# A change to a kernel

A Trainium2 kernel in raw Bass. Each change is traced through the code before it is run; then its result is given, and at the end why.

## The inputs

From the reference program:

~~~python
D_MODEL = 1024
BATCH = 1
SEQ = 512
DEPTH = 2
GRID_W = 64
CTX_LEN = 256
HEAD_DIM = 64
N_HEADS_TOTAL = D_MODEL // HEAD_DIM
A_HEADS = N_HEADS_TOTAL // 2
A_KV_HEADS = A_HEADS // 4
A_REP = A_HEADS // A_KV_HEADS
B_HEADS = N_HEADS_TOTAL // 4
C_HEADS = N_HEADS_TOTAL // 4
DIFF_DIM = HEAD_DIM // 2
WIN_H_MAX = 8
WIN_W = 16
Q_BLOCK = 128
FFN_DIM = ((8 * D_MODEL // 3 + 127) // 128) * 128
ROPE_THETA = 10000.0
EPS = 1e-6
IN_SIZES = (A_HEADS * HEAD_DIM, A_KV_HEADS * HEAD_DIM, A_KV_HEADS * HEAD_DIM,
            B_HEADS * HEAD_DIM, B_HEADS * HEAD_DIM, B_HEADS * HEAD_DIM,
            C_HEADS * HEAD_DIM, C_HEADS * HEAD_DIM, C_HEADS * HEAD_DIM)
IN_COLS = A_HEADS * HEAD_DIM + 2 * A_KV_HEADS * HEAD_DIM + 3 * B_HEADS * HEAD_DIM + 3 * C_HEADS * HEAD_DIM
CHUNK = 64
QBLOCK = 128
MIX_WIDTH = D_MODEL
CONV_WIDTH = MIX_WIDTH // 4
CONV_K = 3
ATT_WIDTH = (MIX_WIDTH - CONV_WIDTH) // 2
DSA_HEADS = ATT_WIDTH // HEAD_DIM
ROPE_DIM = HEAD_DIM // 4
def setup_inputs(seed=0):
    out = dict(first_inputs(seed))
    for name, value in second_inputs(seed + 1).items():
        if name != "x":
            out[name + "_2"] = value
    return out
def setup_inputs(seed=0):
    import zlib
    import numpy as np
    out = dict(_drawn_inputs(seed))
    spreads = {}
    factors = {'b_ada': 3.048,
     'g_norm1': 8.0,
     'gq_a': 8.0,
     'gk_a': 8.0,
     'gq_b': 8.0,
     'gk_b': 8.0,
     'rpb_b': 8.0,
     'gq_c': 8.0,
     'gk_c': 8.0,
     'lambda_q1': 8.0,
     'lambda_k1': 8.0,
     'lambda_q2': 8.0,
     'lambda_k2': 6.825,
     'g_subln': 21.672,
     'g_norm2': 8.0,
     'conv_b': 8.0,
     'rel_bias_2': 3.241}
    for name, (base, spread) in spreads.items():
        noise = np.random.default_rng([zlib.crc32(name.encode()), seed]).standard_normal(out[name].shape)
        drawn = base * np.exp(spread * noise) if base else spread * noise
        out[name] = __import__('jax').numpy.asarray(drawn.astype(out[name].dtype))
    for name, factor in factors.items():
        out[name] = (out[name] * factor).astype(out[name].dtype)
    return out
~~~

## The kernel

This version passes the check below. Parts that the changes do not touch are left out, as marked.

~~~python
import math
from contextlib import ExitStack
import numpy as np
import concourse.bass as bass
from concourse import mybir
F32 = mybir.dt.float32
F32R = mybir.dt.float32r
I32 = mybir.dt.int32
ALU = mybir.AluOpType
ACT = mybir.ActivationFunctionType
AX = mybir.AxisListType
P = 128
D = 1024
KT = D // P
SEQ = 512
CTX = 256
MEM = 256
DEPTH = 2
# ... lines 19 to 23 left out
FT = FFN // P
# ... lines 25 to 35 left out
AHEAD = 2
# ... lines 37 to 45 left out
def constant_arrays():
# ... lines 47 to 51 left out
    pair = np.zeros((P, P), np.float32)
# ... lines 53 to 87 left out
def weight_chunks():
    chunks, ids = [], {}
    def add(key, name, layer, k0, nk, pieces):
        ids.setdefault(key, []).append(len(chunks))
        chunks.append((name, layer, k0, nk, pieces))
# ... lines 93 to 100 left out
                add(("qkv", s, l), "w_in", l, 0, KT, tile["pieces"])
# ... lines 102 to 114 left out
    for l in range(DEPTH):
        for tile in mixer_tiles():
            add(("mix_in", l), "w_in_2", l, 0, KT, tile["pieces"])
# ... lines 118 to 125 left out
        for step in ffn_steps(GROUPS_2, 1):
            if step[0] == "up":
                _, g, j, _ = step
                add(("ff", l), "w_ff1_2", l, 0, KT, cols((GROUPS_2[g][0] + j) * P))
            else:
                _, g, n = step
# ... lines 132 to 137 stand in the diff
    l = key[2]
# ... lines 139 to 148 stand in the diff
GROUPS_1 = [(0, 8), (8, 8), (16, 6)]
GROUPS_2 = [(0, 8), (8, 8), (16, 8), (24, 8)]
def ffn_steps(groups, parts):
    steps = []
    for g in range(len(groups) + 1):
        if g < len(groups):
            steps += [("up", g, j, part) for j in range(groups[g][1]) for part in range(parts)]
# ... lines 156 to 174 left out
        tiles.append(dict(kind="v", col=n * P, pieces=[(0, P, c)]))
# ... lines 176 to 182 left out
    before = [m for m in range(j) if m % 2 == j % 2 and ("blk" in tiles[m] or is_value(tiles[m]))]
# ... lines 184 to 186 left out
    t.append(dict(kind="qk", slot=6, rope=2, scale=1.0, pieces=[(32 * j, 32, 1536) for j in range(4)]))
    t.append(dict(kind="dv", pieces=[(0, 64, 1216), (64, 64, 1568)]))
    t += [dict(kind="qk", slot=m, rope=0, scale=0.125, pieces=[(0, P, 768 + P * m)]) for m in range(3)]
    t.append(dict(kind="qk", slot=3, rope=0, scale=1.0, pieces=[(0, 64, 1152), (64, 64, 1152)]))
# ... lines 191 to 195 left out
CHUNKS, IDS = weight_chunks()
INDEX_STEPS = [(t, h) for t in (3, 2, 1) for h in range(8)]
INDEX_FIRST = 4
ROUNDS = {3: (1, 1, 1, 3, 3, 3, 4), 2: (4, 4, 4, 4), 1: (4, 4, 4, 4)}
ROUND_STEPS = [(t, sum(ROUNDS[t][:i]), n) for t in (3, 2, 1) for i, n in enumerate(ROUNDS[t])]
def index_logits(step, half):
    pair = 2 * (step - INDEX_FIRST) + half - 1 if step < INDEX_FIRST + 3 else step - INDEX_FIRST + 2 if half == 0 else -1
# ... lines 203 to 209 left out
def build(nc, A, out, counts):
# ... lines 211 to 216 left out
    def mark(name, key, by=1):
        totals[name] = totals.get(name, 0) + by
        assert (name, key) not in marked, (name, key)
        marked.add((name, key))
        counts[name, key] = totals[name]
        return sems[name], by
    def at(name, key):
        if strict:
            return sems[name], counts[name, key]
        return sems[name], counts.get((name, key), 1)
    marked = set()
    strict = bool(counts)
    with ctx:
        def sb(name, shape, dt=F32, where=ctx):
            return where.enter_context(nc.sbuf_tensor(name, shape, dt))
        XT = sb("x_t", [P, KT, SEQ])
        CT = sb("ctx_t", [P, KT, CTX])
        HH = sb("h_hi", [P, KT, SEQ], F32R)
        HL = sb("h_lo", [P, KT, SEQ], F32R)
# ... lines 236 to 240 left out
        WORK = sb("work", [P, 4 * 768])
        PACK = sb("const_sb", [P, 8 * P + 64 + 2 + 6 + 1])
        PRM = sb("params", [P, NGRP, P])
        MOD = sb("mod", [P, DEPTH, 48, 2])
# ... lines 245 to 250 left out
        EPSC = sb("eps_cols", [P, 4])
# ... lines 252 to 259 left out
        TOK = sb("tok_stats", [P, 11, 4])
        WARM = sb("table_warm", [P, 16])
        PS = ctx.enter_context(nc.psum_tensor("psum", [P, 8, 512], F32))
# ... lines 263 to 293 left out
        PT = sb("probs_t", [P, 2, 12 * P], where=ph)
# ... lines 295 to 350 left out
        def row_pieces(name):
            c0, n = PCOL[name]
            view = ROW_VIEWS[name] if name in ROW_VIEWS else A[name].rearrange("l (r p) -> (l r) p", p=P)
            a = c0
            while a < c0 + n:
# ... lines 356 to 362 stand in the diff
        def _(sp):
            def rest_of_rows():
# ... lines 365 to 368 left out
                for i, name in enumerate(("lambda_q1", "lambda_k1", "lambda_q2", "lambda_k2")):
                    for l in range(DEPTH):
                        sp.dma_start(LAMV[:, l, i, :], A[name][l:l + 1, :].broadcast_to([P, 32])).then_inc(
                            *mark("lam_in", "last" if (i, l) == (3, DEPTH - 1) else (name, l), 16))
                sp.dma_start(RELC[:, :], bass.AP(A["rel_reversed"].tensor, 0, [[0, P], [REL_SIZE, 12]]),
                             allow_slow_non_contiguous=True).then_inc(*mark("rows_in", "rel_const", 16))
            for i in range(4):
# ... lines 376 to 379 left out
                sp.dma_start(WA[:, i, :, :], w).then_inc(*mark(f"ada_in{i}", "first", 16))
            def table(l, n):
                if n == 0:
                    if l == 0:
                        sp.wait_ge(*at("first_used", ADA_FIRST - 1))
                    else:
                        sp.wait_ge(*at("h_hi", (("n1", "c", l), 0)))
# ... lines 387 to 399 left out
            for c, (name, layer, k0, nk, pieces) in enumerate(CHUNKS):
# ... lines 401 to 409 left out
                if c >= NRAW:
                    sp.wait_ge(*at("w_used" if CHUNKS[c - NRAW][0] == "w_ada" else "w_lo", c - NRAW))
# ... lines 412 to 436 left out
        def lin_bank(i):
            return i % 4
        RMS = [(kind, s, l) for l in range(DEPTH) for kind in ("n1", "n2") for s in streams(l if kind == "n2" else 0)]
        def tok(S):
            return TOK[:, RMS.index(S), 0:TOKENS[S[1]] // P]
        LN_MEAN, LN_VAR, LN_STD, LN_SHIFT = (TOK[:, len(RMS) + i, :] for i in range(4))
# ... lines 443 to 450 left out
        def lo_on_pool(S, k):
            return S[0] in ("ln2", "ln3") and k % 4 != 3
        def ada_last(S, i):
            return [(l, b) for l, b, j in ada_beside(S, i) if j == 3] if i >= 0 else []
        def attention_plan_1(stream, layer):
            nt = TOKENS[stream] // P
# ... lines 457 to 459 left out
            steps, turns, groups = [], [], []
# ... lines 461 to 491 left out
        def attention_plan_2(layer):
            steps, turns, groups = [], [], []
# ... lines 494 to 515 left out
        def attention_plan_3(layer):
            steps, turns, groups = [], [], []
            for t in range(4):
                qc = slice(t * P, (t + 1) * P)
                for pair in range(2):
                    lanes = [[(MQ[:, 4 * pair + 2 * lane + i, qc], MK[:, 4 * pair + 2 * lane + i, :]) for i in range(2)]
                             for lane in range(2)]
                    steps.append(dict(lanes=lanes, nk=MEM, adds=[[], []], mix=None))
                    v = [[MV[:, i, 512 * pair + P * e:512 * pair + P * e + P] for i in range(2)] for e in range(4)]
                    turns.append(dict(parts=[(len(steps) - 1, 0), (len(steps) - 1, 1)], v=v, t=t, group=len(groups)))
# ... lines 526 to 532 stand in the diff
                u["after"] = u["parts"][-1][0]
                u["nk"] = steps[u["after"]]["nk"]
                u["last"] = q == len(turns) - 1 or turns[q + 1]["group"] != u["group"]
                u["first"] = q == 0 or turns[q - 1]["group"] != u["group"]
                for i, lane in u["parts"]:
                    steps[i]["turn"] = q
            att["after"] = {u["after"]: q for q, u in enumerate(turns)}
            att["ends"] = {u["after"]: u["group"] for u in turns if u["last"]}
            for q, u in enumerate(turns):
# ... lines 542 to 607 left out
            k = att["groups"][o]["tile"]
# ... lines 609 to 612 left out
        def diff_out(att, o):
            k0 = 0 if att["S"][1] == "x" else SEQ
            return QK[:, 3 + att["groups"][o]["tile"], k0:k0 + att["nt"] * P]
        def att_scaled(att):
            if att["S"][0] == "att3":
                return ACC[:, :].rearrange("p (k c) -> p k c", c=P)
            return ACC[:, 0:att["nt"] * P]
        def out_bank(att, o):
            return 6 if att["one_out"] else 6 + o % 2
        @block.gpsimd
# ... lines 623 to 631 stand in the diff
            def short_conv(l):
                for m in range(2):
                    cb, cc, ch = (QK2[:, 13 + 2 * i + m, :] for i in range(3))
                    tap_of = QK2[:, 4, :]
                    for i in range(3):
                        pool.wait_ge(*at("raw_copied", (("mix_in", l), 8 + 2 * i + m)))
# ... lines 638 to 646 left out
            for c, (name, _, _, nk, _) in enumerate(CHUNKS):
                if c in norms:
                    S = norms[c]
                    for k in range(KT):
                        if lo_on_pool(S, k):
                            pool.wait_ge(*at("h_hi", (S, k)))
                            nc.gpsimd.tensor_tensor(HL[:, k, :], XT[:, k, :], HH[:, k, :].bitcast(F32),
                                                    ALU.subtract).then_inc(*mark("h_lo_pool", (S, k)))
# ... lines 655 to 666 left out
        def _(pe):
            def product(out_ap, lhs, rhs, nk, normed=None, amid=None, ready=None):
                for k in range(nk):
                    if k == 4 and amid is not None:
                        amid()
                    if ready is not None:
                        pe.wait_ge(*ready(k))
                    if normed is not None:
                        pe.wait_ge(*at("h_lo_pool" if lo_on_pool(normed, k) else "h_lo", (normed, k)))
# ... lines 676 to 679 left out
            def weights(c):
                w = (WH[:, c % NSPLIT], WL[:, c % NSPLIT])
                pe.wait_ge(*at("w_lo", c))
                return w
            def tile_t(c, out_ap, acts, T, nk=KT, normed=None, amid=None, ready=None):
                w = weights(c)
# ... lines 686 to 691 stand in the diff
                        b = (2 * i + half) % 4
                        if 2 * i + half >= 4:
# ... lines 694 to 704 left out
            def tok_rows(bank, column):
                for t in range(column.shape[1]):
                    m = pe.matmul(PS[:, bank, t * P:(t + 1) * P], column[:, t:t + 1].broadcast_to([P, P]), IDENT, start=True,
                                  stop=True)
                return m
            def rms_stat(S):
# ... lines 711 to 715 left out
                tok_sum(ACC, TOKENS[S[1]] // P, bank, 0).then_inc(*mark("stat_done", S))
            def spread(S):
                pe.wait_ge(*at("tok_rstd", S))
                tok_rows(7, tok(S)).then_inc(*mark("rstd_spread", S))
            def ln_shift(ln, S):
                pe.wait_ge(*at("resid", (S, 0 if ln[0] != "ln3" else KT * (len(GROUPS_2) - 1))))
                pe.matmul(PS[:, ln_bank(ln) + 2, :], MEAN.broadcast_to([P, P]), XT[:, 0, :], start=True, stop=True).then_inc(*mark("shift_done", ln))
# ... lines 723 to 735 left out
            def ada(S, i, before):
                for l, b, j in ada_beside(S, i):
# ... lines 738 to 742 left out
                    ada_product(7, lambda k: w[:, k, :], 2, 2 * j, 2 * j, KT).then_inc(*mark("w_used", c))
# ... lines 744 to 748 left out
                return m
            def project(S, tiles, cs, T, rots, normed, beside=lambda i, half: None, ready=None):
# ... lines 751 to 761 stand in the diff
                        aux_bank_free(S, tiles, j)
                        pe.matmul(PS[:, 4 + j % 2, 0:T], BLK[tiles[j]["blk"]], SQ[j % 2][:, 0:T], start=True,
                                  stop=True).then_inc(*mark("blk_done", (S, j)))
                    if 0 <= j < n and is_value(tiles[j]):
                        pe.wait_ge(*at("raw_copied", (S, j)))
                        aux_bank_free(S, tiles, j)
                        if S[0] == "mix_in" and j > INDEX_FIRST:
                            pe.wait_ge(*at("idx_relu", (S[1], len(INDEX_STEPS) - 1)))
                        elif S[0] == "mix_in":
# ... lines 771 to 773 left out
                    if 0 <= j < n and tiles[j]["kind"] == "qk" and tiles[j]["rope"] is not None:
                        if "blk" in tiles[j]:
                            pe.wait_ge(*at("qk_step", (S, j, "norm")))
# ... lines 777 to 785 left out
            def out_ready(att):
                S, groups = att["S"], att["groups"]
                def ready(k):
# ... lines 789 to 801 left out
            def attend(att, before=(), before_turn=(), before_value=(), beside=None):
                S, steps, turns, groups, PTt = att["S"], att["steps"], att["turns"], att["groups"], att["PT"]
# ... lines 804 to 916 left out
            def ffn(S, cs, T, groups, parts, normed, ln=None, before_last=None):
                up = 0
                down = 0
                for n, step in enumerate(ffn_steps(groups, parts)):
                    if step[0] == "up":
                        if up >= 4:
                            if parts == 2:
# ... lines 924 to 930 stand in the diff
                        if down >= 4:
                            pe.wait_ge(*at("resid", (S, down - 4)))
                        if m == 0:
                            pe.wait_ge(*at("hid_lo", (S, groups[g][0] + groups[g][1] - 1)))
                        tile_t(cs[n], PS[:, 4 + down % 4, 0:T], (GH[:, g % 2], GL[:, g % 2]), T, groups[g][1])
# ... lines 936 to 940 left out
            def layer_norm(S, mem_tiles=None):
                b = ln_bank(S)
                if mem_tiles is not None:
                    mem_tiles([0])
                pe.wait_ge(*at("sum_step", ((S, "mean"), "total")))
                tok_sum(ACC, 4, b + 3, 0)
                pe.wait_ge(*at("sum_step", ((S, "var"), "total")))
                tok_sum(RSTD, 4, b + 3, 4).then_inc(*mark("stat_done", S))
                if mem_tiles is not None:
                    mem_tiles([1])
                pe.wait_ge(*at("tok_rstd", S))
                tok_rows(b + 2, LN_STD).then_inc(*mark("rstd_spread", S))
                pe.wait_ge(*at("tok_mean", S))
                tok_rows(b + 1, LN_SHIFT).then_inc(*mark("mean_spread", S))
                if mem_tiles is not None:
                    mem_tiles([2, 3])
            def first_turn(b):
                pe.wait_ge(*at("ada_rows", (0, b)))
                ada_turn(FIRST_ROW, lambda n: PS[:, 4, 8 * b + 2 * n:8 * b + 2 * n + 2]).then_inc(*mark("first_turned", b))
# ... lines 960 to 967 left out
            def first_block(b):
                pe.wait_ge(*at(f"ada_in{b}", "first"))
# ... lines 970 to 995 left out
                    project(("qkv", s, l), qkv_tiles(s, l), IDS["qkv", s, l], TOKENS[s], {0: PAIR, 2: PAIR}, ("n1", s, l))
# ... lines 997 to 999 left out
                        S, n = ("qkv", "x", l), len(qkv_tiles("x", l))
# ... lines 1001 to 1017 left out
            for l in range(DEPTH):
                def logits(step, half):
                    if 1 <= step < 4 and half == 0:
                        pair = step - 1
# ... lines 1022 to 1025 left out
                        pe.matmul(PS[:, 4 + pair % 2, :], FLIP, TBK[:, 2 * pair:2 * pair + 2, :], start=True, stop=True).then_inc(
                            *mark("rel_flipped", (l, pair)))
                    for n in index_logits(step, half):
                        t, h = INDEX_STEPS[n]
                        if n == 0:
                            pe.wait_ge(*at("rope_step", (("mix_in", l), 2, "sum")))
                            pe.wait_ge(*at("v_copied", (("mix_in", l), 3)))
# ... lines 1033 to 1041 left out
                project(("mix_in", l), mixer_tiles(), IDS["mix_in", l], SEQ, {0: HALF_D, 2: HALF_I},
                        ("ln3", l - 1) if l else None, logits, None if l else lambda k: at("h_lo", ("x", k)))
                att = attention_plan_2(l)
                S, n = ("mix_in", l), len(mixer_tiles())
# ... lines 1046 to 1074 left out
            for i in (0, 2, 4, 6, 1, 3, 5, 7):
                for k in range(4):
                    if i < 2:
                        pe.wait_ge(*at("x_ready", (("ln3", DEPTH - 1), 4 * i + k)))
# ... lines 1079 to 1082 left out
        def _(act):
            def split(c):
                nk = CHUNKS[c][3]
                act.wait_ge(*at(f"w_loaded{c % NRAW}", c))
                if c >= NSPLIT:
                    act.wait_ge(*at("w_used", c - NSPLIT))
                nc.scalar.activation(WH[:, c % NSPLIT, 0:nk, :], RAW[:, c % NRAW, 0:nk, :], ACT.Copy).then_inc(
                    *mark("w_hi", c))
            def gain_rows():
                for l in range(DEPTH):
                    for i, name in enumerate(GAINS):
                        c = PCOL["gains"][0] + l * len(GAINS) + i
                        w = A[name].shape[1]
# ... lines 1096 to 1104 stand in the diff
                warmed.append(n)
                nc.scalar.activation(WARM[:, n:n + 1], EPSC[:, 0:1], ACT.Sqrt)
            def square(S, tile, k, ready):
                act.wait_ge(*ready)
                if k >= 4:
                    act.wait_ge(*at("sum_step", (S, max(k - 4, 1))))
                nc.scalar.activation(SQ4[k % 4][:, 0:tile.shape[1]], tile, ACT.Square).then_inc(*mark("sq_ready", (S, k)))
            def rms_std(S):
# ... lines 1113 to 1119 stand in the diff
                        *mark("h_hi", (S, k)))
            def project(S, tiles, cs, T, dst, off, beside=lambda i, half: None):
                n = len(tiles)
                for i in range(n + 1):
                    beside(i - 1, 0)
                    if i < n:
                        split_ahead(cs[i])
                        beside(i - 1, 1)
                        t = tiles[i]
                        ps = PS[:, lin_bank(i), 0:T]
                        act.wait_ge(*at("w_used", cs[i]))
# ... lines 1131 to 1141 left out
                    if 0 <= j < n and "blk" in tiles[j]:
                        act.wait_ge(*at("blk_done", (S, j)))
                        if j >= 2 and "blk" in tiles[j - 2]:
                            act.wait_ge(*at("qk_step", (S, j - 2, "norm")))
                        nc.scalar.activation(TMP[j % 2][:, 0:T], PS[:, 4 + j % 2, 0:T], ACT.Sqrt,
                                             bias=EPSC[:, 0:1], scale=1.0 / (64, 32)[tiles[j]["blk"]]).then_inc(
                                                 *mark("blk_std", (S, j)))
            def beside_residual(S, down, n, T, x, rms=None, ln=None, first=None):
                def one(k):
# ... lines 1151 to 1154 left out
                    if first is not None:
                        act.wait_ge(*at("resid", (S, down + k)))
                        nc.scalar.activation(HH[:, k, :], x[:, k, :], ACT.Copy).then_inc(*mark("h_hi", (first, k)))
# ... lines 1158 to 1172 left out
            def attend(att):
                S, steps, turns, groups, PTt = att["S"], att["steps"], att["turns"], att["groups"], att["PT"]
# ... lines 1175 to 1186 left out
                for i in range(len(steps) + 5):
# ... lines 1188 to 1191 left out
                    for block in ada_last(S, i - 1):
                        act.wait_ge(*at("w_used", IDS["ada", block[0], block[1], 3][0]))
# ... lines 1194 to 1202 left out
                    if i < len(steps):
                        st = steps[i]
                        for lane in range(2):
                            act.wait_ge(*at("neg_max", (S, i, lane)))
                            if st["free"][lane] is not None:
# ... lines 1208 to 1210 left out
                                else:
                                    act.wait_ge(*at("group_turned", (S, turns[j]["fills"][-1][0])))
# ... lines 1213 to 1248 left out
            def ffn(S, cs, T, l, groups, parts, x, rms=None, ln=None, first=None):
# ... lines 1250 to 1260 left out
                def hidden_hi(q):
                    g, j = place[q]
                    act.wait_ge(*at("prod_ready", (S, q)))
                    if g >= 2 and j == 0:
                        act.wait_ge(*at("w_used", downs[g - 2]))
                    nc.scalar.activation(GH[:, g % 2, j, 0:T], mid(MG, q, T), ACT.Copy).then_inc(
                        *mark("hid_hi", (S, q)))
                up = 0
                for n, step in enumerate(steps):
# ... lines 1270 to 1277 left out
                    act.wait_ge(*at("w_used", cs[n]))
                    if q >= mids(T):
                        act.wait_ge(*at("hid_lo", (S, q - mids(T))))
                    if parts == 2:
                        i = part * FT + q
                        nc.scalar.activation(mid((MU, MG)[part], q, T), PS[:, lin_bank(up), 0:T], ACT.Identity,
                                             bias=prm("conv_b", l * 2 * FT + i),
# ... lines 1285 to 1295 left out
                    else:
                        nc.scalar.activation(mid(MU, q, T), PS[:, lin_bank(up), 0:T], ACT.Relu).then_inc(
                            *mark("mid_ready", (S, up)))
                        if q >= 1:
                            hidden_hi(q - 1)
# ... lines 1301 to 1307 stand in the diff
                act.wait_ge(*at("tok_var", S))
                nc.scalar.activation(LN_STD, LN_VAR, ACT.Sqrt, bias=EPSC[:, 1:2]).then_inc(*mark("tok_std", S))
                if cs is not None:
                    evict(0)
                name = S[0]
                for k in range(KT):
                    if cs is not None:
                        split_ahead(cs[k + 2])
                        evict(k + 1)
                    act.wait_ge(*at("norm_mid", (S, k)))
                    nc.scalar.activation(XT[:, k, :], XT[:, k, :], ACT.Identity, bias=prm(name + "_b_2", S[1] * KT + k),
                                         scale=prm(name + "_g_2", S[1] * KT + k)).then_inc(*mark("x_ready", (S, k)))
                    if S != ("ln3", DEPTH - 1):
                        act.wait_ge(*at("x_ready", (S, k)))
                        nc.scalar.activation(HH[:, k, :], XT[:, k, :], ACT.Copy).then_inc(*mark("h_hi", (S, k)))
# ... lines 1323 to 1343 left out
            def first_squares(s):
                S, x = ("n1", s, 0), XT if s == "x" else CT
                for k in range(KT):
                    if s == "c" and k < 4:
                        m = KT - 4 + k
                        act.wait_ge(*at("sum_step", (("n1", "x", 0), m if m < KT - 1 else "total")))
# ... lines 1350 to 1354 left out
            rms_std(("n1", "x", 0))
            rms_std(("n1", "c", 0))
            first_row(2)
            first_row(3)
            for c in range(AHEAD):
                split(c)
# ... lines 1361 to 1367 stand in the diff
                        act.dma_start(RPB_PAD, RPBR[:, :].unsqueeze(1).broadcast_to([120, 64, P])).then_inc(
                            *mark("pad_written", "rpb", 16))
                if l == 0:
                    act.wait_ge(*at("param_step", "lam_sum"))
                    nc.scalar.activation(LAM[:, :, 0:2], LAM[:, :, 2:4], ACT.Exp).then_inc(*mark("param_act", "lam_exp"))
                for s in streams(l):
# ... lines 1374 to 1380 stand in the diff
                            act.dma_start(MEMN[:, i, :], A["mem_2"][0, i * P:(i + 1) * P, :]).then_inc(
                                *mark("mem_in", "last" if i else 0, 16))
                        act.dma_start(POSI, A["positions_2"][0:1, :].broadcast_to([P, SEQ])).then_inc(
                            *mark("tab_in", "pos", 16))
                    ffn(("ffn", s, l), IDS["ffn", s, l], TOKENS[s], l, GROUPS_1, 2, XT if s == "x" else CT,
                        rms=("n1", s, l + 1) if l + 1 < DEPTH else None, first="x" if l == DEPTH - 1 else None)
            for l in range(DEPTH):
# ... lines 1388 to 1391 left out
                def beside(step, half):
                    for n in index_logits(step, half):
                        t = INDEX_STEPS[n][0]
                        act.wait_ge(*at("idx_done", (l, n)))
                        if n >= 2:
                            act.wait_ge(*at("idx_step", (l, n - 2)))
                        nc.scalar.activation(TMP[n % 2][:, 0:(t + 1) * P], PS[:, 4 + n % 2, 0:(t + 1) * P],
                                             ACT.Relu).then_inc(*mark("idx_relu", (l, n)))
                project(("mix_in", l), mixer_tiles(), IDS["mix_in", l], SEQ, QK2, 0, beside)
# ... lines 1401 to 1405 left out
                def evict(n):
                    act.wait_ge(*at("w_used", IDS[kv][n]))
# ... lines 1408 to 1411 left out
                layer_norm(("ln1", l), IDS[kv], evict)
                for n in range(KT + 2, 2 * KT + 1):
                    if n < 2 * KT:
                        split_ahead(IDS[kv][n])
                    evict(n - 1)
                for n in range(KT):
                    split_ahead(IDS["mem_q", l][n])
                    act.wait_ge(*at("w_used", IDS["mem_q", l][n]))
                    nc.scalar.activation(MQ[:, n, :], PS[:, lin_bank(n), :], ACT.Copy, scale=1.0 / 16).then_inc(
# ... lines 1421 to 1429 stand in the diff
                    *mark("out_copied", i))
                if i % 2:
                    act.wait_ge(*at("out_copied", i))
# ... lines 1433 to 1436 left out
        def _(dve):
# ... lines 1438 to 1440 left out
            def lo(name, key, out_ap, full, hi):
                nc.vector.tensor_tensor(out_ap, full, hi.bitcast(F32), ALU.subtract).then_inc(*mark(name, key))
# ... lines 1443 to 1460 left out
            def norm(S, src, T, gain, bias):
                dve.wait_ge(*at("rstd_spread", S))
                for k in range(KT + 1):
                    if k < KT:
                        if k >= 2:
                            dve.wait_ge(*at("h_lo", (S, k - 2)))
                        nc.vector.scalar_tensor_tensor(TMP[k % 2][:, 0:T], src[:, k, 0:T], gain(k), PS[:, 7, 0:T],
                                                       ALU.mult, ALU.mult).then_inc(*mark("norm_mid", (S, k)))
                    if k:
                        j = k - 1
                        dve.wait_ge(*at("h_hi", (S, j)))
                        nc.vector.scalar_tensor_tensor(HL[:, j, 0:T], TMP[j % 2][:, 0:T], bias(j),
                                                       HH[:, j, 0:T].bitcast(F32), ALU.add, ALU.subtract).then_inc(
                                                           *mark("h_lo", (S, j)))
            def project(S, tiles, cs, T, dst, off, tables, v_dst, beside=lambda i, half: None):
                n = len(tiles)
                rotated = []
                for i in range(n + 2):
                    beside(i - 1, 0)
                    j = i - 1
                    if 0 <= j < n and "blk" in tiles[j]:
# ... lines 1482 to 1487 left out
                        nc.vector.scalar_tensor_tensor(q, q, HG[:, S[2], t["gain"]:t["gain"] + 1], r, ALU.mult,
                                                       ALU.mult).then_inc(*mark("qk_step", (S, j, "norm")))
# ... lines 1490 to 1511 left out
            def residual(S, n, c, ps, k, T, x, gate, scale, prev=None):
                dve.wait_ge(*at("w_used", c))
# ... lines 1514 to 1520 left out
            def beside_residual(S, n, k, T, x, rms=None, ln=None, first=None):
# ... lines 1522 to 1526 left out
                if first is not None:
                    for m in ((k - 2,) if 2 <= k < KT - 1 else range(KT - 3, KT) if k == KT - 1 else ()):
                        dve.wait_ge(*at("h_hi", (first, m)))
# ... lines 1530 to 1547 left out
            def attend(att):
                S, steps, turns, groups, PTt = att["S"], att["steps"], att["turns"], att["groups"], att["PT"]
                prob = att["prob"]
                w = att["nt"] * P
                for i in range(len(steps) + 5):
# ... lines 1553 to 1597 left out
                        nc.vector.tensor_copy(sub_stats(att, o), PS[:, turn_bank(b), 0:2 * att["nt"]]).then_inc(
                            *mark("sub_taken", (S, b)))
                    q = att["after"].get(i - 1)
                    if q is not None:
                        for b, a, chunks, who in turns[q]["fills"]:
                            if who == "pt_copied_dve":
# ... lines 1604 to 1607 left out
                                nc.vector.tensor_copy(PTt[:, q % 2, a * P:a * P + n], PS[:, turn_bank(b), 0:n]).then_inc(
# ... lines 1609 to 1658 left out
            def angle(i):
# ... lines 1660 to 1663 left out
                r, turns = ROPE2[:, i, :], WORK[:, 2048:2560]
# ... lines 1665 to 1675 left out
            def ffn(S, cs, T, l, groups, parts, x, gate, rms=None, ln=None, first=None, before_last=None):
# ... lines 1677 to 1693 left out
                up = down = 0
                for n, step in enumerate(ffn_steps(groups, parts)):
# ... lines 1696 to 1714 left out
                    if parts == 2:
# ... lines 1716 to 1718 left out
                        dve.wait_ge(*at("mid_ready", (S, up)))
                        own("conv_step", (S, up, "before"), nc.vector.scalar_tensor_tensor(
                            m[:, 1:T], ps[:, 0:T - 1], prm("conv_w", i), m[:, 1:T], ALU.mult, ALU.add))
                        nc.vector.scalar_tensor_tensor(
                            m[:, 0:T - 1], ps[:, 1:T], prm("conv_w", i + 4 * FT), m[:, 0:T - 1],
                            ALU.mult, ALU.add).then_inc(*mark("conv_step", (S, up, "after")))
# ... lines 1725 to 1740 left out
            def layer_norm(S):
                b = ln_bank(S)
                dve.wait_ge(*at("stat_done", S))
                own("tok_step", (S, "mean"), nc.vector.tensor_copy(LN_MEAN, PS[:, b + 3, 0:4]))
                own("tok_step", (S, "square"), nc.vector.tensor_tensor(LN_VAR, LN_MEAN, LN_MEAN, ALU.mult))
                nc.vector.tensor_tensor(LN_VAR, PS[:, b + 3, 4:8], LN_VAR, ALU.subtract).then_inc(*mark("tok_var", S))
                dve.wait_ge(*at("tok_std", S))
                own("tok_rstd", S, nc.vector.reciprocal(LN_STD, LN_STD))
                nc.vector.tensor_tensor(LN_SHIFT, LN_MEAN, LN_STD, ALU.mult).then_inc(*mark("tok_mean", S))
                def low(k):
                    if S != ("ln3", DEPTH - 1) and not lo_on_pool(S, k):
                        dve.wait_ge(*at("h_hi", (S, k)))
                        lo("h_lo", (S, k), HL[:, k, :], XT[:, k, :], HH[:, k, :])
                dve.wait_ge(*at("rstd_spread", S))
                for k in range(KT):
                    own("norm_step", (S, k), nc.vector.tensor_tensor(XT[:, k, :], XT[:, k, :], PS[:, b + 2, :], ALU.mult))
                    if k == 0:
                        dve.wait_ge(*at("mean_spread", S))
                    nc.vector.tensor_tensor(XT[:, k, :], XT[:, k, :], PS[:, b + 1, :], ALU.subtract).then_inc(
                        *mark("norm_mid", (S, k)))
                    if k >= 2:
                        low(k - 2)
                low(KT - 2)
                low(KT - 1)
# ... lines 1765 to 1817 left out
            for S in (("n1", "x", 0), ("n1", "c", 0)):
                for k in range(KT):
                    if S[1] == "c" and k == 1:
                        dve.wait_ge(*at("stat_done", ("n1", "x", 0)))
# ... lines 1822 to 1828 left out
            for l in range(DEPTH):
                for s in ("c", "x"):
# ... lines 1831 to 1840 left out
                    nt = TOKENS[s] // P
                    project(("qkv", s, l), qkv_tiles(s, l), IDS["qkv", s, l], TOKENS[s], QK, SEQ if si else 0, ROPE,
                            lambda t: VN[:, t0:t0 + nt, t["col"]:t["col"] + P])
# ... lines 1844 to 1854 left out
                for s in streams(l):
# ... lines 1856 to 1859 left out
                    ffn(("ffn", s, l), IDS["ffn", s, l], TOKENS[s], l, GROUPS_1, 2, x,
                        lambda k: MOD[:, l, 40 + k, si:si + 1], rms=("n1", s, l + 1) if l + 1 < DEPTH else None,
                        first="x" if l == DEPTH - 1 else None, before_last=turn_mem if l == DEPTH - 1 else None)
            for l in range(DEPTH):
                def beside(step, half):
                    if 2 <= step < 5 and half == 0:
                        pair = step - 2
                        ps = PS[:, 4 + pair % 2, :].rearrange("p (h c) -> p h c", h=2)
                        dve.wait_ge(*at("rel_flipped", (l, pair)))
                        nc.vector.tensor_copy(TBK[:, 2 * pair:2 * pair + 2, 0:P], ps[:, :, 0:P]).then_inc(
                            *mark("bias_step", ("rel_low", l, pair)))
                        nc.vector.tensor_tensor(TBK[:, 2 * pair:2 * pair + 2, P:2 * P], ps[:, :, P:2 * P],
                                                CAUSAL.unsqueeze(1).broadcast_to([P, 2, P]), ALU.add).then_inc(
                                                    *mark("bias_step", ("rel", l, pair)))
                    if step == INDEX_FIRST and half == 0:
                        dve.wait_ge(*at("v_copied", (("mix_in", l), 3)))
                        own("idx_step", (l, "weights"), nc.vector.tensor_scalar(IW[:, :, :], DV[:, :, 64:72], 8.0 ** -0.5,
                                                                               None, ALU.mult))
                    for n in index_logits(step, half):
                        t, h = INDEX_STEPS[n]
                        nk = (t + 1) * P
                        sc = DMASK[:, t, 0:nk]
                        w = IW[:, t, h:h + 1]
                        dve.wait_ge(*at("idx_relu", (l, n)))
                        if h == 0:
                            ins = nc.vector.tensor_scalar(sc, TMP[n % 2][:, 0:nk], w, None, ALU.mult)
                        else:
                            ins = nc.vector.scalar_tensor_tensor(sc, TMP[n % 2][:, 0:nk], w, sc, ALU.mult, ALU.add)
                        own("idx_step", (l, n), ins)
                        if h == 7:
                            last = DMASK[:, t, t * P:nk]
                            own("idx_step", (l, t, "causal"), nc.vector.tensor_tensor(last, last, CAUSAL, ALU.add))
                    if half == 0 and index_rounds(step) is not None:
                        t, r0, nr = index_rounds(step)
                        sc = DMASK[:, t, 0:(t + 1) * P]
                        for r in range(r0, r0 + nr):
                            own("idx_step", (l, t, r, "max"), nc.vector.max(TOP8[:, :], sc))
                            own("idx_step", (l, t, r, "out"), nc.vector.match_replace(sc, TOP8[:, :], sc, TAKEN))
                        if r == TOPK // 8 - 1:
                            own("idx_step", (l, t, "mask"), nc.vector.tensor_scalar(sc, sc, TAKEN / 2, NEG, ALU.is_gt,
                                                                                   ALU.mult))
                    if step == 2 and half == 0:
                        nc.vector.tensor_copy(DMASK[:, 0, 0:P], CAUSAL).then_inc(*mark("bias_step", ("first", l)))
                project(("mix_in", l), mixer_tiles(), IDS["mix_in", l], SEQ, QK2, 0, ROPE2,
                        lambda t: DV[:, :, :] if t["kind"] == "dv" else VN2[:, :, t["col"]:t["col"] + P], beside)
# ... lines 1905 to 1943 left out
~~~

## The check

Each version is built for the chip and then run in the instruction-level simulator with its race detector on. The run must end, and the outputs must be finite and agree with the reference within bounds. A version can fail by a data race, a semaphore race, a deadlock, NaN or inf, wrong values, a read of memory that it has not written, or a refusal by the build. The simulator fills memory that was never written with NaN and refuses most reads of bytes that still belong to an earlier tile. The race detector takes semaphore waits and drains, with what follows from them, as order. Queue order serves between TensorE's matmuls and transposes, except in the row-tile case below; on another engine it does not order a compute instruction's write after an earlier compute instruction's read, whatever the distance. It also counts as data races, when nothing orders them, two engines on one PSUM bank and 32-partition quadrant, reads included; two matmuls from different row tiles of one tiling mode into one bank and quadrant; and two Pool instructions in which different Q7 cores both read or both write the same 16 partitions, the cores being counted from each operand's start partition. A wait on an engine's compute instruction covers its earlier compute instructions. Most reads of SBUF or PSUM bytes last written under another tensor's name are refused, padding included.

## Change 1, to the kernel above

~~~diff
--- before.py
+++ after.py
@@ -132,6 +132,7 @@
                 add(("ff", l), "w_ff2_2", l, GROUPS_2[g][0], GROUPS_2[g][1], cols(n * P))
     return chunks, ids
 ADA_FIRST = 4
+ADA_LAST = 36
 def ada_beside(key, step):
     if key[0] != "att" or key[1] != "x":
         return []
@@ -139,10 +140,8 @@
     parts = [(l, b, j) for b in range(ADA_FIRST, 12) for j in range(4)]
     if l == 0:
         parts += [(1, b, j) for b in range(ADA_FIRST) for j in range(4)]
-        pair = step if step < 12 else step // 2 + 6 if step % 2 == 0 else len(parts)
-    else:
-        pair = step // 2 if step % 2 == 0 else len(parts)
-    return parts[2 * pair:2 * pair + 2]
+    pair = step - ADA_LAST + len(parts) // 2
+    return parts[2 * pair:2 * pair + 2] if pair >= 0 else []
 def streams(layer):
     return ("x", "c")[:DEPTH - layer]
 TOKENS = {"x": SEQ, "c": CTX}
@@ -356,7 +355,7 @@
                 b = min(c0 + n, (a // P + 1) * P)
                 yield a, PROWS[a % P:a % P + b - a, a // P, :], view[a - c0:b - c0, :]
                 a = b
-        ROPE_LAG, BIAS_LAG = (8, 1), 8
+        ROPE_LAG, BIAS_LAG = (8, 2), 8
         def wide(slot):
             return slot.rearrange("p k c -> p (k c)").rearrange("p (k n) -> p k n", n=4 * P)
         @block.sync
@@ -526,7 +525,7 @@
                     groups.append(dict(tile=4 * pair, diff=None))
             return finish_plan(("att3", layer), steps, turns, groups, PT3, 1)
         def finish_plan(S, steps, turns, groups, PTt, nt):
-            att = dict(one_out=bool(ada_beside(S, 0)), ada_bank={}, S=S, steps=steps, turns=turns, groups=groups, PT=PTt, nt=nt)
+            att = dict(one_out=S[:2] == ("att", "x"), ada_bank={}, S=S, steps=steps, turns=turns, groups=groups, PT=PTt, nt=nt)
             att["wide"] = any(st["nk"] > 512 for st in steps)
             att["prob"] = PROBS[768 if att["wide"] else 512]
             for q, u in enumerate(turns):
@@ -623,9 +622,9 @@
         def _(pool):
             norms = {}
             for l in range(DEPTH):
-                norms[IDS["ff", l][AHEAD]] = ("ln2", l)
+                norms[IDS["ff", l][AHEAD + 1]] = ("ln2", l)
                 if l + 1 < DEPTH:
-                    norms[IDS["mix_in", l + 1][AHEAD]] = ("ln3", l)
+                    norms[IDS["mix_in", l + 1][AHEAD + 1]] = ("ln3", l)
             def own(name, key, ins):
                 ins.then_inc(*mark(name, key))
                 pool.wait_ge(*at(name, key))
@@ -686,6 +685,16 @@
                 product(out_ap, lambda a, k: w[a][:, k, :], lambda b, k: acts[b][:, k, 0:T], nk, normed, amid, ready).then_inc(
                     *mark("w_used", c))
             H = (HH, HL)
+            def first_tiles(cs, T, normed):
+                ws = [weights(c) for c in cs[:2]]
+                for k in range(KT):
+                    pe.wait_ge(*at("h_lo_pool" if lo_on_pool(normed, k) else "h_lo", (normed, k)))
+                    for i, w in enumerate(ws):
+                        for n, (a, b) in enumerate(((0, 0), (0, 1), (1, 0))):
+                            m = pe.matmul(PS[:, lin_bank(i), 0:T], w[a][:, k, :], H[b][:, k, 0:T], start=(k == 0 and n == 0),
+                                          stop=(k == KT - 1 and n == 2))
+                        if k == KT - 1:
+                            m.then_inc(*mark("w_used", cs[i]))
             def turn_in(S, ns):
                 for i in ns:
                     for half in range(2):
@@ -751,11 +760,14 @@
                 n = len(tiles)
                 for i in range(n + 2):
                     beside(i - 1, 0)
-                    if i < n:
+                    if i == 0 and normed is not None:
+                        first_tiles(cs, T, normed)
+                    elif i == 1 and normed is not None:
+                        beside(0, 1)
+                    elif i < n:
                         if i >= 4:
                             pe.wait_ge(*at("raw_copied", (S, i - 4)))
-                        tile_t(cs[i], PS[:, lin_bank(i), 0:T], H, T, normed=None if i else normed,
-                               amid=lambda: beside(i - 1, 1), ready=None if i else ready)
+                        tile_t(cs[i], PS[:, lin_bank(i), 0:T], H, T, amid=lambda: beside(i - 1, 1), ready=None if i else ready)
                     j = i - 1
                     if 0 <= j < n and tiles[j]["kind"] == "qk" and "blk" in tiles[j]:
                         pe.wait_ge(*at("raw_squared", (S, j)))
@@ -924,7 +936,10 @@
                                 pe.wait_ge(*at("conv_step", (S, up - 4, "after")))
                             else:
                                 pe.wait_ge(*at("mid_ready", (S, up - 4)))
-                        tile_t(cs[n], PS[:, lin_bank(up), 0:T], H, T, normed=None if up else normed)
+                        if up == 0:
+                            first_tiles(cs, T, normed)
+                        elif up > 1:
+                            tile_t(cs[n], PS[:, lin_bank(up), 0:T], H, T)
                         up += 1
                     else:
                         _, g, m = step
@@ -1096,9 +1111,13 @@
                         to = PROWS[c % P:c % P + 1, c // P, :].rearrange("p (r w) -> p r w", w=w)
                         act.dma_start(to, A[name][l:l + 1, :].unsqueeze(1).broadcast_to([1, P // w, w])).then_inc(
                             *mark("gains_in", "last" if (l, i) == (DEPTH - 1, len(GAINS) - 1) else (name, l), 16))
+            split_early = set()
             def split_ahead(c):
-                if c + AHEAD < len(CHUNKS) and CHUNKS[c + AHEAD][0] != "w_ada":
+                if c + AHEAD < len(CHUNKS) and CHUNKS[c + AHEAD][0] != "w_ada" and c not in split_early:
                     split(c + AHEAD)
+            def split_beside_norm(c):
+                split_ahead(c)
+                split_early.add(c)
             warmed = []
             def warm_sqrt():
                 n = len(warmed)
@@ -1113,7 +1132,8 @@
                 act.wait_ge(*at("stat_done", S))
                 nc.scalar.activation(tok(S), rms_sums(S), ACT.Sqrt, bias=EPSC[:, 0:1]).then_inc(
                     *mark("tok_std", S))
-            def norm(S, T, bias):
+            def norm(S, T, bias, first):
+                split_beside_norm(first)
                 for k in range(KT):
                     act.wait_ge(*at("norm_mid", (S, k)))
                     nc.scalar.activation(HH[:, k, 0:T], TMP[k % 2][:, 0:T], ACT.Identity, bias=bias(k)).then_inc(
@@ -1301,7 +1321,9 @@
                         if q == total - 1:
                             hidden_hi(q)
                     up += 1
-            def layer_norm(S, cs=None, evict=None):
+            def layer_norm(S, cs=None, evict=None, first=None):
+                if first is not None:
+                    split_beside_norm(first)
                 if cs is not None:
                     split_ahead(cs[0])
                     split_ahead(cs[1])
@@ -1361,7 +1383,7 @@
             for l in range(DEPTH):
                 for s in ("c", "x"):
                     T, x = TOKENS[s], XT if s == "x" else CT
-                    norm(("n1", s, l), T, lambda k: MOD[:, l, k, int(s == "c"):int(s == "c") + 1])
+                    norm(("n1", s, l), T, lambda k: MOD[:, l, k, int(s == "c"):int(s == "c") + 1], IDS["qkv", s, l][0])
                     project(("qkv", s, l), qkv_tiles(s, l), IDS["qkv", s, l], TOKENS[s], QK, SEQ if s == "c" else 0)
                     if (s, l) == ("c", 0):
                         act.wait_ge(*at("bias_in", "rpb"))
@@ -1374,7 +1396,8 @@
                     attend(attention_plan_1(s, l))
                     out_proj(("out", s, l), IDS["out", s, l], TOKENS[s], XT if s == "x" else CT, rms=("n2", s, l))
                 for s in streams(l):
-                    norm(("n2", s, l), TOKENS[s], lambda k: MOD[:, l, 24 + k, int(s == "c"):int(s == "c") + 1])
+                    norm(("n2", s, l), TOKENS[s], lambda k: MOD[:, l, 24 + k, int(s == "c"):int(s == "c") + 1],
+                         IDS["ffn", s, l][0])
                     if l == DEPTH - 1:
                         act.wait_ge(*at("h_lo", (("n2", s, l), KT - 1)))
                         for i in range(2):
@@ -1421,9 +1444,9 @@
                         *mark("raw_copied", (("mem_q", l), n)))
                 attend(attention_plan_3(l))
                 out_proj(("mem_out", l), IDS["mem_out", l], SEQ, XT, ln=("ln2", l))
-                layer_norm(("ln2", l))
+                layer_norm(("ln2", l), first=IDS["ff", l][0])
                 ffn(("ff", l), IDS["ff", l], SEQ, l, GROUPS_2, 1, XT, ln=("ln3", l))
-                layer_norm(("ln3", l))
+                layer_norm(("ln3", l), first=IDS["mix_in", l + 1][0] if l + 1 < DEPTH else None)
             for i in (0, 2, 4, 6, 1, 3, 5, 7):
                 act.wait_ge(*at("out_turned", i))
                 nc.scalar.activation(OUTS[:, i // 2, 512 * (i % 2):512 * (i % 2) + 512], PS[:, OUT_BANK[i], :], ACT.Copy).then_inc(
~~~

### Trace

1. The hunks in diff order.
 - `ADA_LAST = 36` and `ada_beside`: move the w_ada chunks to the end of x attention, two chunks per step.
 - `ROPE_LAG` goes from (8, 1) to (8, 2): the lag of table work.
 - `one_out`: now chosen by the attention's key, not by `ada_beside(S, 0)`.
 - Pool `norms`: the Pool lows of ln2 and ln3 move from before chunk `[AHEAD]` to before chunk `[AHEAD + 1]`.
 - `first_tiles`: new. Products of chunks cs[0] and cs[1] are interleaved over k into PSUM banks `lin_bank(0)`=0 and `lin_bank(1)`=1; semaphores w_lo, h_lo, h_lo_pool, w_used.
 - PE `project` and `ffn`: tiles 0 and 1 go through `first_tiles`.
 - ACT `split_ahead`, `split_beside_norm`, `norm`, `layer_norm` and their callers: the split of cs[0]+2 is issued before the norm.

2. `ada_beside`, layer 0: parts = 8·4 + 4·4 = 48, so pair = step − 36 + 24 = step − 12. Step 11 gives −1, hence []; step 12 gives pair 0; step 35 gives pair 23, parts 46 and 47. Step 36 gives pair 24, an empty slice. Layer 1: 32 parts, pair = step − 20, so steps 20 to 35. Would attention have 36 steps? The old layer 0 already reached step 34 (34//2 + 6 = 23). The plan for x is left out, so the range of steps cannot be completed here. Chunk ids in `weight_chunks` and the engines' calls use the same function.

3. `one_out`: formerly true exactly for x attention, since step 0 had parts. Now step 0 has none, and `S[:2] == ("att", "x")` preserves True. `out_bank` stays 6, leaving bank 7 for ada's product. That closes it. The code using `ROPE_LAG` is left out.

4. Early splits. Could `split(c + AHEAD)` before the norm deadlock? It waits `w_used` of cs[0] + 2 − NSPLIT. NSPLIT is left out. With 3 or more the wait is on a chunk before cs[0], already consumed by earlier PE work that does not need the coming norm. With 2 it would wait on cs[0] itself, whose product needs `h_hi` from ACT afterwards. The printed lines do not give the number, so no fault rests on it. `split_early` prevents the second split: `split_ahead(cs[0])` in the following project finds c in the set. Marks stay unique.

5. Pool order. Before: ff[2]'s low came after the norm lows, because ACT split ff[2] after the norm. Now ACT splits ff[2] first, Pool forms its w_lo, then before ff[3] the norm lows. ACT splits ff[3] in `split_ahead(cs[1])`, after the norm. The order agrees with ACT's, so no cycle arises between these two.

6. PE weights. `first_tiles` waits w_lo of cs[0] and cs[1] before its first matmul. Chunk cs[1] is cs[0]+1, split two chunks ahead by the preceding work, so it does not need the norm's end. `w_used` marks occur at k = 7, i = 0 then i = 1: program order, each with its own count. In `ffn`, up = 1 emits nothing and increments up; up = 2 resumes `tile_t`. In `project`, i = 1 calls `beside(0, 1)`. For i = 0 the dropped `beside(-1, 1)` has index pair 2·(−5) + 0 = −10, which selects no sensible step; the rest of that function is left out.

7. The two groups sit in different banks, so the `start` of one does not clear the other's bits: on the Trainium skill's PSUM page a first matmul clears only its own bank × quadrants.

8. When is bank 1 free? Formerly tile 1 was issued after tile 0's eighth k, hence after every low of the norm. Now bank 1 is written at k = 0, after only the low of k = 0. For n1 and n2, DVE's `norm` reads bank 7 alone, and ACT's `h_hi` for k = 0 follows ACT's earlier copies out of banks 0 to 3; a wait on it covers those. That case holds.

9. For the layer norm the spreads sit in `b + 1` and `b + 2` with b = `ln_bank(S)`. Its definition is left out, so what values can it have for ln3? `ln_shift` writes bank b + 2 once `resid` 24 is done (`KT * (len(GROUPS_2) - 1)` = 24), while the last downs, 25 to 31, use `4 + down % 4`, i.e. all of banks 4 to 7, for residuals beside which the shift serves. So b + 2 has to be in 0..3, and b is at most 1. The mean in b + 1 must not be bank 0, since tile 0 already overlapped the norm in the passing code. That leaves b = 0 or b = 1. The layer norm uses b+1, b+2, b+3 and leaves b idle, which fits b = 0: bank 0 reserved for overlapping tile 0, with 1, 2, 3 for the norm. ln1 by contrast runs beside mem tiles in 0..3 and fits b = 4, so b = 4 for ln2 would keep `ff` clear.

10. With b = 0 take ln3 of layer 0, then `project(("mix_in", 1), ...)` with normed ("ln3", 0). DVE runs, for each k, `nc.vector.tensor_tensor(XT[:, k, :], XT[:, k, :], PS[:, b + 1, :], ALU.subtract)`: bank 1 is read for k = 0..7. PE at k = 0 waits `h_lo_pool` (S, 0). That follows h_hi 0, x_ready 0 and norm_mid 0, so only DVE's first subtract is ordered. PE then writes `PS[:, lin_bank(1), 0:T]`, bank 1, while DVE still has k = 1..7 to read. Nothing orders them: `first_tiles` has no wait on norm_mid 7.

11. Does a later wait close it? The waits for k = 1..7 come after the first write of bank 1, so none helps. It is a write under a reader on one bank and all quadrants, which the Trainium skill's PSUM page gives as a collision. It would also corrupt the mean for later k, but the detector meets the unordered access first.

12. Ranking: the bank 1 conflict at ln3 → mix_in of layer 1 leads, resting on the inferred b = 0. With b = 1 the norm would keep to banks 2, 3, 4 and both tiles would be clear. The unseen NSPLIT and the attention lines come next as risks. The forecast is a data race on PSUM bank 1 between PE's second tile and DVE's subtract of the spread mean.

Verdict before the run: it fails with a data race (chance of passing: 30 in 100).

### Result

The version failed with a data race.

~~~text
PsumBankConflict: PSUM bank conflict (core 0): PE WRITE(psum) and the earlier DVE READ(psum) both use PSUM bank 1, partitions 0-31, and nothing orders them: the earlier instruction is DVE instruction #2153 and engine PE is only synchronized with DVE instructions through #2149.
Prior Instruction I-34332 : DVE TensorTensor wait:S[norm_step]>=19 out=[dt.float32@x_t_set+1024:[[4096, 128], [1, 512]]] in=[dt.float32@x_t_set+1024:[[4096, 128], [1, 512]], dt.float32@psum_set+512:[[4096, 128], [1, 512]]] op=AluOpType.subtract  update:S[norm_mid]++1
Current Instruction I-19436 :  PE Matmult out=[dt.float32@psum_set+512:[[4096, 128], [1, 512]]] in=[dt.float32r@h_hi_set:[[4096, 128], [1, 512]], dt.float32r@w_hi_set+2048:[[3072, 128], [1, 128]]] start_tensor_calc=True stop_tensor_calc=False tile_size=(128, 128) tile_position=(0, 0) 
~~~

## Trying a fix

Step 10 found it. DVE's subtract reads `psum_set+512`, bank 1; `norm_step` 19 = 8 + 8 + 3 makes it ln3 of layer 0, k = 2. PE's Matmult with `h_hi_set` k = 0 is tile 1. The mean needs a bank that `first_tiles` leaves alone.

~~~diff
--- before.py
+++ after.py
@@ -436,4 +436,6 @@
         def lin_bank(i):
             return i % 4
+        def mean_bank(S):
+            return ln_bank(S) + (3 if S[0] == "ln3" and S[1] + 1 < DEPTH else 1)
         RMS = [(kind, s, l) for l in range(DEPTH) for kind in ("n1", "n2") for s in streams(l if kind == "n2" else 0)]
         def tok(S):
@@ -967,5 +969,5 @@
                 tok_rows(b + 2, LN_STD).then_inc(*mark("rstd_spread", S))
                 pe.wait_ge(*at("tok_mean", S))
-                tok_rows(b + 1, LN_SHIFT).then_inc(*mark("mean_spread", S))
+                tok_rows(mean_bank(S), LN_SHIFT).then_inc(*mark("mean_spread", S))
                 if mem_tiles is not None:
                     mem_tiles([2, 3])
@@ -1780,5 +1782,5 @@
                     if k == 0:
                         dve.wait_ge(*at("mean_spread", S))
-                    nc.vector.tensor_tensor(XT[:, k, :], XT[:, k, :], PS[:, b + 1, :], ALU.subtract).then_inc(
+                    nc.vector.tensor_tensor(XT[:, k, :], XT[:, k, :], PS[:, mean_bank(S), :], ALU.subtract).then_inc(
                         *mark("norm_mid", (S, k)))
                     if k >= 2:
~~~

The mean of ln3 before `mix_in` goes to bank 3, whose statistics DVE has read before `tok_mean`, on which PE waits. Tiles 0 and 1 then meet no reader, and tiles 2 and 3 follow the `h_lo` wait for k = 7. Other norms keep their banks, the last ln3 included, beside which output turns run. No count changes. The left-out lines behind `ROPE_LAG` and the moved `w_ada` chunks may still hide a second fault. Chance of passing: 82 in 100.

The patched version passed the check.

The pass confirms that the mean's bank was the fault, and the patch cures it: neither of the first two tiles writes a bank that ln3 still reads. It adds no wait and gives up none of the overlap; the patched version was not run on a chip. `first_tiles` also follows ln2 into `ff`, where `mean_bank` keeps `b + 1`, and that passed as it stands. No hunk was tested alone.

## Why change 1 failed

The check requires that two engines on one PSUM bank and quadrant be ordered. Before the change, tile 1 was issued after tile 0 had waited for all eight lows. Low 7 is DVE's own (7 % 4 = 3), behind every subtract.

A chip would be harmed: the Trainium skill's PSUM page gives `PSUM_COLLISION` and wrong data, and tile 1 also overwrites the mean. Not run on a chip.

The trace in hindsight. The forecast was right, by the right cause. Steps 9 and 10 decided it, and both hold.

Step 9's b = 0 was inferred from a left-out `ln_bank`; `psum_set+512` settles it for ln3, and b = 1 is out. The guess that ln2 uses b = 4 stays unproved. Step 4's open NSPLIT is settled as 3: `w_hi_set` has a row of 3072 elements, 8·128 = 1024 per slot. The attention and table lines stayed unseen, and the patched version passes with those hunks unchanged.

To carry over. When a change starts a second matmul group before a norm has finished, list every PSUM bank the norm still reads in its later trips, and check that the group writes none of them in the same quadrants, or that its first write there is ordered after the last of those reads, not just after the first trip's.
